# A change to a kernel

A Trainium2 kernel in Tile. Each change is traced through the code before it is run; then its result is given, and at the end why.

## The inputs

From the reference program:

~~~python
D_MODEL = 1024
BATCH = 1
SEQ = 256
DEPTH = 1
HEAD_DIM_A = 64
N_HEADS_A = 8
WIDTH_A = N_HEADS_A * HEAD_DIM_A
DILATED_BRANCHES = ((128, 1), (512, 4), (2048, 16))
N_HEADS_B = 8
QK_NOPE_DIM = 64
QK_ROPE_DIM = 32
V_HEAD_DIM = 64
QK_HEAD_DIM_B = QK_NOPE_DIM + QK_ROPE_DIM
Q_LORA_RANK = 768
KV_LORA_RANK = 256
WIDTH_B = N_HEADS_B * V_HEAD_DIM
ROPE_THETA = 10000.0
MIX_WIDTH = WIDTH_A + WIDTH_B
D_FF = 4 * D_MODEL
REL_BUCKETS = 32
REL_MAX_DIST = 2048
Q_BLOCK = 128
EPS = 1e-6
IN_SPLITS = (WIDTH_A, WIDTH_A, WIDTH_A, Q_LORA_RANK, KV_LORA_RANK, QK_ROPE_DIM)
IN_WIDTH = sum(IN_SPLITS)
DEPTH_2 = 2
PLE_DIM = 256
N_HEADS = 16
HEAD_DIM = 64
ATT_DIM = N_HEADS * HEAD_DIM
NSA_KV_HEADS = 4
NSA_KV_DIM = NSA_KV_HEADS * HEAD_DIM
CMP_BLOCK = 32
CMP_STRIDE = 16
CMP_HIDDEN = 256
SEL_BLOCK = 64
SEL_TOPN = 16
WINDOW = 512
NSA_Q_BLOCK = 64
NSA_PROJ = ATT_DIM + 6 * NSA_KV_DIM + 3 * N_HEADS
MOBA_KV_HEADS = 4
MOBA_KV_DIM = MOBA_KV_HEADS * HEAD_DIM
MOBA_BLOCK = 256
def setup_inputs(seed=0):
    out = dict(first_inputs(seed))
    for name, value in second_inputs(seed + 1).items():
        if name != "x":
            out[name + "_2"] = value
    return out
def setup_inputs(seed=0):
    import zlib
    import numpy as np
    out = dict(_drawn_inputs(seed))
    spreads = {}
    factors = {'qnorm_a_g': 4.199,
     'knorm_a_g': 4.011,
     'cq_norm_g': 5.852,
     'ckv_norm_g': 3.437,
     'qnorm_b_g': 3.586,
     'knorm_b_g': 3.232,
     'ln_ple_2': 5.016,
     'a_q_norm_2': 6.274,
     'a_k_norm_2': 4.851,
     'a_ck_pos_2': 7.173,
     'kv_norm_2': 3.31,
     'k_norm_shared_2': 5.31,
     'b_q_norm_2': 5.324,
     'moe_b_group_2': 6.15,
     'moe_b_expert_2': 3.996}
    for name, (base, spread) in spreads.items():
        noise = np.random.default_rng([zlib.crc32(name.encode()), seed]).standard_normal(out[name].shape)
        drawn = base * np.exp(spread * noise) if base else spread * noise
        out[name] = jnp.asarray(drawn.astype(out[name].dtype))
    for name, factor in factors.items():
        out[name] = (out[name] * factor).astype(out[name].dtype)
    return out
~~~

## The kernel

This version passes the check below. Parts that the changes do not touch are left out, as marked.

~~~python
import math
from contextlib import ExitStack
import numpy as np
import concourse.bass as bass
import concourse.tile as tile
from concourse import mybir
from concourse._compat import with_exitstack
F32 = mybir.dt.float32
F32R = mybir.dt.float32r
BF16 = mybir.dt.bfloat16
I32 = mybir.dt.int32
AF = mybir.ActivationFunctionType
OP = mybir.AluOpType
AX = mybir.AxisListType
PSUM = bass.MemoryType.PSUM
DRAM = bass.MemoryType.DRAM
ENG = mybir.EngineType
S = 256
D = 1024
EPS = 1e-6
NEG = -1e30
FAR = 1e34
CAP = 32
STAGE = 768
NB, SB, PB = 20, 5, 8
SLOPES = [2.0 ** (-8.0 * (i + 1) / 16) for i in range(16)]
def _buckets(dist):
    dist = np.asarray(dist, dtype=np.int64)
    safe = np.maximum(dist, 1).astype(np.float32)
    large = 16 + (np.log(safe / 16) / math.log(2048 / 16) * 16).astype(np.int64)
    large = np.minimum(large, 31)
    return np.where(dist < 16, dist, large).astype(np.int32)
def _constants():
    p = np.arange(128)
    j = np.arange(256)
    parts = {}
    dist = 128 + p[:, None] - j[None, :]
    parts["ndm"] = np.where(dist >= 0, -dist, -FAR)
    parts["islope"] = np.broadcast_to(1.0 / np.asarray(SLOPES), (128, 16))
    n = np.arange(16)
    dc = np.zeros((128, 2, 16))
    for t in range(2):
        dd = (t * 128 + p)[:, None] - (16 * n + 31)[None, :]
        dc[:, t] = np.where((dd >= 0) & (n < 15)[None, :], -dd, -FAR)
    parts["slope"] = np.broadcast_to(np.asarray(SLOPES), (128, 16))
    parts["ndc"] = dc.reshape(128, 32)
    s = np.arange(128)
    parts["iota"] = np.broadcast_to(s // CAP * S + s % CAP, (128, 128))
    parts["w4"] = np.broadcast_to(np.arange(4, 0, -1), (128, 4))
    parts["w32"] = np.broadcast_to(np.arange(32, 0, -1) / 64.0, (128, 32))
    parts["kq"] = np.broadcast_to(4.0 * S * np.arange(8) + 1.0, (128, 8))
    parts["ebase"] = np.broadcast_to(float(S) * np.arange(64) % (32 * S), (128, 64))
    parts["emask"] = np.where(p[:, None] // CAP == np.arange(4)[None, :], 0.5, 0.0)
    parts["hmask"] = (p[:, None] // 16 == np.arange(8)[None, :])
    inv = 1.0 / (np.float32(10000.0) ** (np.arange(0, 32, 2, dtype=np.float32) / np.float32(32)))
    parts["inv"] = np.broadcast_to(inv.astype(np.float32), (128, 16))
    cols, off, arrs = {}, 0, []
    for k, a in parts.items():
        a = np.asarray(a, dtype=np.float32)
        cols[k] = (off, a.shape[1])
        off += a.shape[1]
        arrs.append(a)
    return np.ascontiguousarray(np.concatenate(arrs, axis=1)), cols
def _dil_constants():
    i = np.arange(384)
    d = i - 127
    ok = (d >= 0) & (d <= 255)
    dd = np.maximum(d, 0)
    oh = np.zeros((32, 384), np.float32)
    oh[_buckets(dd), i] = ok
    cnt = (dd <= 128).astype(np.int64) + (dd % 4 == 0) + (dd % 16 == 0)
    ok = ok & (cnt > 0)
    lc = np.where(ok, np.log(np.maximum(cnt, 1)), NEG)
    return oh, np.ascontiguousarray(np.broadcast_to(lc, (8, 384)).astype(np.float32))
def _sel():
    sel = np.zeros((128, 2, 128), np.float32)
    for b in range(2):
        for hh in range(8):
            for nn in range(15):
                sel[(2 * b + hh // 4) * 16 + nn, b, 16 * hh + nn] = 1.0
    return sel.reshape(128, 256)
_CONST, _COLS = _constants()
_SEL = _sel()
_TRI = np.ascontiguousarray(np.arange(128)[:, None] <= np.arange(128)[None, :]).astype(np.float32)
_OH, _LOGC = _dil_constants()
def _gain_columns(I):
    cols, off, arrs = {}, 0, []
    def add(name, a):
        nonlocal off
        cols[name] = (off, a.shape[1])
        off += a.shape[1]
        arrs.append(a)
    def wide(a):
        return a.reshape(-1, 128).T
    def pair(a):
        return np.concatenate([a, a]).reshape(128, 1)
    def rest(a):
        return np.concatenate([a[:64], np.ones(64, a.dtype)]).reshape(128, 1)
    def rows(a):
        return np.broadcast_to(a.reshape(1, -1), (128, a.size))
    add("mix", wide(I["norm_mix_g"]))
    add("cq", wide(I["cq_norm_g"]))
    add("ckv", wide(I["ckv_norm_g"]))
    add("ffn", wide(I["norm_ffn_g"]))
    add("lmix", wide(I["ln_mix_2"]))
    add("lffn", wide(I["ln_ffn_2"]))
    add("lple", wide(I["ln_ple_2"]))
    add("kvn", wide(I["kv_norm_2"]))
    add("qa", pair(I["qnorm_a_g"]))
    add("qb", rest(I["qnorm_b_g"]))
    add("aq", pair(I["a_q_norm_2"][0]))
    add("bq", pair(I["b_q_norm_2"][0]))
    add("ka", pair(I["knorm_a_g"]))
    add("kb", rest(I["knorm_b_g"]))
    for i in range(3):
        add(f"ak{i}", pair(I["a_k_norm_2"][0, i]))
    add("ksh", pair(I["k_norm_shared_2"]))
    add("ckpos", wide(I["a_ck_pos_2"]))
    add("cvpos", wide(I["a_cv_pos_2"]))
    add("ropeq", rows(I["qnorm_b_g"][64:]))
    add("ropek", rows(I["knorm_b_g"][64:]))
    for l in range(2):
        add(f"gperm{l}", I["ln_ffn_2"][l].reshape(128, 8))
        add(f"rbias{l}", rows(np.concatenate([I["moe_b_group_2"][l], I["moe_b_expert_2"][l]])))
    add("relb", np.concatenate([I["rel_bias"], np.zeros((96, 8), I["rel_bias"].dtype)]))
    wr = []
    for l in range(2):
        w = np.concatenate([I["moe_w_group_2"][l], I["moe_w_expert_2"][l]], axis=1)
        wr.append(w.reshape(8, 128, 36).transpose(1, 0, 2).reshape(128, 288))
    w2 = [I[w][0].reshape(2, 128, 64).transpose(1, 0, 2).reshape(128, 128) for w in ("a_ck_w2_2", "a_cv_w2_2")]
    return (np.ascontiguousarray(np.concatenate(arrs, axis=1)), cols, np.ascontiguousarray(np.stack(wr)),
            np.ascontiguousarray(np.concatenate(w2, axis=1)))
_SMALL_COLS = {}
class Arena:
    def __init__(self, pool, n):
        self.pool, self.t, self.kind = pool, {}, {}
        self.free = {(i, 0, 2048): i - n for i in range(n)}
        self.held = {}
        self.clock = 0
    def whole(self):
        return sum(1 for b in self.free if b[2] == 2048)
    def take(self, key, cols, dtype):
        size = 512
        while size < cols:
            size *= 2
        assert key not in self.held, key
        fit = [b for b in self.free if b[2] == 2048 or (b[2] >= size and self.kind[b[0]] == dtype)]
        assert fit, f"no room for {key}: {sorted(map(str, self.held))}"
        i, off, n = min(fit, key=lambda b: (b[2], self.free[b]))
        stamp = self.free.pop((i, off, n))
        if n == 2048:
            self.kind[i] = dtype
            self.t[i] = self.pool.tile([128, 2048], dtype, tag=f"a{i}", name=f"a{i}")
        while n > size:
            n //= 2
            self.free[(i, off + n, n)] = stamp
        self.held[key] = (i, off, n)
        return self.t[i][:, off:off + cols]
    def drop(self, key):
        i, off, n = self.held.pop(key)
        self.clock += 1
        while n < 2048:
            mate = (i, off ^ n, n)
            if mate not in self.free:
                break
            self.free.pop(mate)
            off, n = off & ~n, 2 * n
        self.free[(i, off, n)] = self.clock
class Stream:
    def __init__(self, arena, items):
        self.arena, self.items, self.ready = arena, iter(items), []
        self.limit, self.n, self.held = 0, 0, 0
        self.peek = next(self.items, None)
    def emit(self):
        key, cols, load = self.peek
        self.n += 1
        name = f"w{self.n}"
        view = self.arena.take(name, cols, F32)
        self.held += 1
        self.ready.append((key, name, load(view)))
        self.peek = next(self.items, None)
    def pump(self):
        while self.peek is not None and self.held < self.limit and self.arena.whole():
            self.emit()
    def room(self, peak):
        self.limit = NB - peak
        self.pump()
    def next(self, key):
        if not self.ready:
            self.emit()
        k, name, views = self.ready.pop(0)
        assert k == key, (k, key)
        self.pump()
        return name, views
    def drop(self, name):
        self.arena.drop(name)
        self.held -= 1
        self.pump()
    def ktiles(self, key, n):
        while n > 0:
            name, views = self.next(key)
            for v in views:
                yield v
                n -= 1
            self.drop(name)
@with_exitstack
def block_kernel(ctx, tc, I, out, stop=None):
    nc = tc.nc
    mm = nc.tensor.matmul
    V, A, G = nc.vector, nc.scalar, nc.gpsimd
    const = ctx.enter_context(tc.tile_pool(name="const", bufs=1))
    big = ctx.enter_context(tc.tile_pool(name="big", bufs=1))
    sring = ctx.enter_context(tc.tile_pool(name="sring", bufs=SB))
    pr = ctx.enter_context(tc.tile_pool(name="pr", bufs=PB))
    tiny = ctx.enter_context(tc.tile_pool(name="tiny", bufs=2))
    keep = ctx.enter_context(tc.tile_pool(name="keep", bufs=1))
    psum = ctx.enter_context(tc.tile_pool(name="psum", bufs=8, space=PSUM))
    dram = ctx.enter_context(tc.tile_pool(name="dram", bufs=1, space=DRAM))
    ctx.enter_context(tc.manual_schedule(engines={ENG.PE, ENG.SP}))
    def bank(name="bank"):
        return psum.tile([128, 512], F32, tag="bank", name=name)
    def sq2(name="sq"):
        return pr.tile([128, 512], F32, tag="sq", name=name)
    arena = Arena(big, NB)
    def take(key, shape, dtype=F32):
        n = math.prod(shape)
        v = arena.take(key, n, dtype)
        if len(shape) > 1:
            names = "abcdef"[:len(shape)]
            v = v.rearrange(f"p ({' '.join(names)}) -> p {' '.join(names)}",
                            **dict(zip(names, shape)))
        return v
    def drop(*keys):
        for k in keys:
            arena.drop(k)
        W.pump()
    def kpn(ap):
        return ap.rearrange("(k p) n -> p k n", p=128)
    def panel(key, src, per):
        nk, n = src.shape[1], src.shape[2]
        for k0 in range(0, nk, per):
            kk = min(per, nk - k0)
            def load(v, k0=k0, kk=kk):
                v = v.rearrange("p (k n) -> p k n", n=n)
                nc.sync.dma_start(v, src[:, k0:k0 + kk])
                return [v[:, i] for i in range(kk)]
            yield key, kk * n, load
    def out_panels(key, w, order=(0, 4)):
        for k0 in order:
            for c in range(2):
                yield from panel(key, w[:, k0:k0 + 4, c * 512:(c + 1) * 512], 4)
# ... lines 252 to 256 left out
                def load(v, e=e):
                    v = v.rearrange("p (a n) -> p a n", a=2)
                    for a, src in enumerate((I["moe_w_gate_2"], I["moe_w_up_2"])):
                        nc.sync.dma_start(v[:, a], src[l, e].rearrange("(p k) f -> p (k f)", k=8))
                    return v
                yield "gate_up", 2048, load
            for e in range(4 * q, 4 * q + 4, 2):
                def load(v, e=e):
                    v = v.rearrange("p (e n) -> p e n", e=2)
                    nc.sync.dma_start(v, I["moe_w_down_2"][l, e:e + 2].rearrange("e p n -> p e n"))
                    return v
# ... lines 268 to 306 left out
    cid = const.tile([128, 128], F32, name="cid")
# ... lines 308 to 310 left out
    W = Stream(arena, weights())
    small = const.tile([128, I["c_small"].shape[1]], F32, name="small")
    nc.scalar.dma_start(small, I["c_small"])
    for c in range(2):
        for t in range(2):
            nc.sync.dma_start(h[:, t, c * 512:(c + 1) * 512], I["x"][0, t * 128:(t + 1) * 128, c * 512:(c + 1) * 512])
        W.room(NB - 1 - 2 * c)
    posi = const.tile([128, 2], I32, name="posi")
    nc.sync.dma_start(posi, I["positions"].rearrange("o (t p) -> p (o t)", p=128))
    cst = const.tile([128, _CONST.shape[1]], F32, name="cst")
# ... lines 321 to 328 left out
    def C(name, rows=128):
        o, n = _COLS[name]
        return cst[:rows, o:o + n]
    def P(name, rows=128):
        o, n = _SMALL_COLS[name]
        return small[:rows, o:o + n]
    def gain(key, i=0, rows=128):
        o, _ = _SMALL_COLS[key]
        return small[:rows, o + i:o + i + 1]
    qsc = const.tile([128, 4], F32, name="qsc")
# ... lines 339 to 341 left out
    def done(name):
        if stop == name:
            for t in range(2):
                nc.sync.dma_start(out[0, t * 128:(t + 1) * 128], h[:, t])
            return True
        return False
    def drain(g):
        for _ in g:
            pass
    def weave(main, filler, ratio, due=0.0):
        for _ in main:
            due += ratio
            while due >= 1.0:
                due -= 1.0
                next(filler, None)
        drain(filler)
    def stream(main, *fills):
        due = [0.0] * len(fills)
        for i, _ in enumerate(main):
            for j, (first, rate, fill) in enumerate(fills):
                if i >= first:
                    due[j] += rate
                    while due[j] >= 1.0:
                        due[j] -= 1.0
                        next(fill, None)
        for f in fills:
            drain(f[2])
    def rest(n):
        for _ in range(n):
            yield
    def chain(*gens):
        for g in gens:
            yield from g
    def rsqrt(dst, x, n):
        f = tiny.tile([128, 2, 32], F32, tag="rs", name="rs")
# ... lines 377 to 385 left out
        b = tiny.tile([128, 32], F32, tag="rsb", name="rsb")[:, :n]
# ... lines 387 to 389 left out
    class Rstd:
        def __init__(self, name):
            self.ss = tiny.tile([128, 2, 2], F32, tag="ss", name="ss")
            self.name = name
        def add(self, c, t):
            junk = sq2("junk")
            A.activation(junk, h[:, t, c * 512:(c + 1) * 512], AF.Square, accum_out=self.ss[:, c, t:t + 1])
        def get(self):
            x = tiny.tile([128, 2], F32, tag="ssx", name="ssx")
            V.tensor_tensor(x, self.ss[:, 0], self.ss[:, 1], OP.add)
            V.tensor_scalar(x, x, 1.0 / D, EPS, OP.mult, OP.add)
            r = keep.tile([128, 2], F32, tag="r_" + self.name, name="r")
            rsqrt(r, x, 2)
            return r
    def transp2(src, f, n, b):
        for i in range(n):
            for t in range(2):
                nc.tensor.transpose(b[:, i * 256 + t * 128:i * 256 + t * 128 + 128], src(t, f + i), ident)
    def new_xt(key):
        return [take(f"{key}{i}", [8, S], F32R) for i in range(2)]
    def drop_xt(key):
        drop(f"{key}0", f"{key}1")
# ... lines 412 to 424 left out
    def hsrc(t, f):
        return h[:, t, f * 128:(f + 1) * 128]
    nsplit = [0]
    def split(wv):
        n = wv.shape[1]
        s = sring.tile([128, 1024], F32R, tag="s", name="s")
        hi, lo = s[:, :n], s[:, 512:512 + n]
        nsplit[0] += 1
        if nsplit[0] % 4 == 0:
            G.tensor_scalar(hi, wv, 1.0, 0.0, OP.mult, OP.add)
        else:
            A.copy(hi, wv)
        (G if nsplit[0] % 4 == 2 else V).tensor_tensor(lo, wv, hi.bitcast(F32), OP.subtract)
        return hi, lo
    def mm3(ps, xh, xl, hi, lo, st, sp):
        mm(ps, xh, hi, start=st, stop=False)
        mm(ps, xh, lo, start=False, stop=False)
        mm(ps, xl, hi, start=False, stop=sp)
    def acc_k(xt, k, w, ps, st, sp):
        hi, lo = split(w)
        for t in range(2):
            ts = slice(t * 128, (t + 1) * 128)
            mm3(ps[t], xt[0][:, k, ts], xt[1][:, k, ts], hi, lo, st, sp)
    late = []
    def flush():
        while late:
            late.pop(0)()
# ... lines 452 to 465 left out
    def proj(xt, key, n, after, nk=8, mid=None):
        ps = []
        def banks():
            ps.extend(bank("pj")[:, :n] for _ in range(2))
            return ps
        for k, _ in enumerate(steps_of(W.ktiles(key, nk), xt, 0, nk, banks, True, True)):
            if mid is not None and nk // 2 - 2 <= k + 1 < nk // 2:
                next(mid, None)
            yield
        late.append(lambda: after(ps))
    def proj2(specs, mid):
        ps = [[bank("pj") for _ in range(2)] for _ in specs]
        for half in range(2):
            for i, (xt, key, after) in enumerate(specs):
                st = steps_of(W.ktiles(key, 4), xt, 4 * half, 4 * half + 4, lambda: ps[i], half == 0, half == 1)
                for k, _ in enumerate(st):
                    if not half and i and k % 2:
                        next(mid, None)
                    yield
                if half:
                    late.append(lambda after=after, p=ps[i]: after(p))
    def head_ss(dst, ps, nh, hd, scale):
        sq = sq2()
        sv = sq[:, :nh * hd].rearrange("p (h d) -> p h d", d=hd)
        A.activation(sv, ps, AF.Square, scale=scale)
        V.tensor_reduce(dst, sv, AX.X, OP.add)
    nev = [0]
    class Unit:
        def __init__(self, qT, kT, bias, v0, v1, o, hb, slope=1.0, start=True, stop=True, fin=None, post=None):
            self.__dict__.update(locals())
    class Pair:
        def __init__(self, a, b, gate=None):
            self.u, self.gate = (a, b), gate
        def scores(self):
# ... lines 500 to 503 left out
            nd = tiny.tile([128, 2, 2, 2], F32, tag="nd", name="nd", bufs=5)
# ... lines 505 to 519 left out
        def turn(self):
            self.pt = []
            for p in self.p:
                b = bank("ptp")
                for i in range(3):
                    nc.tensor.transpose(b[:, i * 128:(i + 1) * 128], p[:, i * 128:(i + 1) * 128], ident)
                pt = sq2("PT")
                nev[0] += 1
                (A.copy if nev[0] % 3 else V.tensor_copy)(pt[:, 0:384], b[:, 0:384])
                self.pt.append(pt)
        def pv(self):
            for u, pt in zip(self.u, self.pt):
                mm(u.o()[u.hb:u.hb + 64, 0:256], u.v0, pt[:, 0:256], start=u.start, stop=False)
            for u, pt in zip(self.u, self.pt):
                mm(u.o()[u.hb:u.hb + 64, 128:256], u.v1, pt[:, 256:384], start=False, stop=u.stop)
            for u in self.u:
                if u.fin is not None:
                    u.fin()
            for u in self.u:
                if u.post is not None:
                    u.post()
# ... lines 541 to 555 left out
        def __init__(self, mix, idx):
            self.mix, self.idx, self.b = mix, idx, None
        def __call__(self):
            if self.b is None:
                self.b = bank("ops")
            return self.b
        def put(self):
            o = self.b[:, 0:256]
            hi, lo = self.mix[0][:, self.idx], self.mix[1][:, self.idx]
            A.copy(hi, o)
            V.tensor_tensor(lo, o, hi.bitcast(F32), OP.subtract)
    class OutProj:
        def __init__(self, mix, key, rst):
            self.mix, self.key, self.rst = mix, key, rst
            self.ps = {}
        def part(self, c, k0):
            first = c not in self.ps
            if first:
                self.ps[c] = [bank("pj") for _ in range(2)]
            for k, w in enumerate(W.ktiles(self.key, 4), k0):
                acc_k(self.mix, k, w, self.ps[c], first and k == k0, not first and k == k0 + 3)
                yield
            if not first:
                add_h(self.ps.pop(c), c, self.rst)
    def add_h(ps, c, rst):
        for t in range(2):
            hv = h[:, t, c * 512:(c + 1) * 512]
            V.tensor_tensor(hv, ps[t], hv, OP.add)
            if rst is not None:
                rst.add(c, t)
    def heads_T(dst, src, nh, width, g):
        for f in range(0, nh, 2):
            b = bank("htp")
            for i in range(2):
                for t in range(2):
                    nc.tensor.transpose(b[:width, i * 256 + t * 128:i * 256 + t * 128 + 128], src(t, f + i), ident)
            A.activation(dst[:width, f:f + 2], b[:width, :].rearrange("p (a s) -> p a s", s=S), AF.Copy, scale=g)
            yield
    class Stage:
        def __init__(self, cols):
            self.t, self.o = keep.tile([128, cols], F32, tag="stage", name="stage"), 0
        def __call__(self, *shape, dt=F32):
            n = math.prod(shape)
            v = self.t[:, self.o:self.o + n]
            self.o += n
            assert self.o <= self.t.shape[1]
            if dt != F32:
                v = v.bitcast(dt)
            if len(shape) > 1:
                names = "abcdef"[:len(shape)]
                v = v.rearrange(f"p ({' '.join(names)}) -> p {' '.join(names)}", **dict(zip(names, shape)))
            return v
    def rope(dst1, dst2, x1, x2, w, t, nh, eng):
        sh = [128, nh, 16]
        tb = [rt[:, w, i, t].unsqueeze(1).to_broadcast(sh) for i in range(4)]
        uvzy = sq2("ru")[:, 0:64 * nh].rearrange("p (a h d) -> p a h d", a=4, h=nh)
        u, v, z, y = [uvzy[:, i] for i in range(4)]
        eng.tensor_tensor(u, x1, tb[0], OP.mult)
        eng.tensor_tensor(v, x2, tb[1], OP.mult)
        eng.tensor_tensor(z, x2, tb[2], OP.mult)
        eng.tensor_tensor(y, x1, tb[3], OP.mult)
        eng.tensor_tensor(dst1, u, v, OP.subtract)
        eng.tensor_tensor(dst2, z, y, OP.add)
    def load_wr(l):
        o, _n = _SMALL_COLS["lffn"]
        w = sq2("wr")[:, 0:288].rearrange("p (k n) -> p k n", n=36)
        nc.scalar.dma_start(w, I["c_wr"][l].rearrange("p (k n) -> p k n", n=36))
        V.tensor_tensor(w, w, small[:, o + 8 * l:o + 8 * l + 8].unsqueeze(2).to_broadcast([128, 8, 36]), OP.mult)
        return w
    class Router:
        def __init__(self, l, wr):
            self.wr, self.b = wr, None
            self.xf = take("xf", [8, S])
            self.hr = [take(f"hr{i}", [2, D], F32R) for i in range(2)]
# ... lines 630 to 652 left out
    def ple_load(l):
        pv_ = sq2("ple_p").rearrange("p (t n) -> p t n", t=2)
        nc.sync.dma_start(pv_, I["p_2"][l, 0].rearrange("(t p) n -> p t n", p=128))
        return pv_
    def ple_T(pv_):
        pT = take("pT", [2, 2, S], F32R)
        b = bank("tps")
        transp2(lambda t, f: pv_[:, t, f * 128:(f + 1) * 128], 0, 2, b)
        hv, lv = [pT[:, i].rearrange("p a s -> p (a s)") for i in range(2)]
        A.copy(hv, b)
        V.tensor_tensor(lv, b, hv.bitcast(F32), OP.subtract)
        return [pT[:, 0], pT[:, 1]]
    def ple_proj(pT):
        pj = take("pj", [2, 1024])
        name, ws = W.next("ple_p")
        for c in range(2):
            ps = [bank("pj") for _ in range(2)]
            for k in range(2):
                acc_k(pT, k, ws[k][:, c * 512:(c + 1) * 512], ps, k == 0, k == 1)
                yield
            for t in range(2):
                A.copy(pj[:, t, c * 512:(c + 1) * 512], ps[t])
        W.drop(name)
        drop("pT")
        pjs.append(pj)
    pjs = []
    class Step:
        def __init__(self, d, ahead=False):
# ... lines 681 to 687 left out
            self.dT = pr.tile([128, 256], F32R, tag="sq", name="dT")
            self.ej = tiny.tile([128, 4], F32, tag="ej", name="ej", bufs=4)
            self.cs = tiny.tile([128, 2], F32, tag="cs", name="cs", bufs=4)
            self.xe = self.xet() if ahead else None
            self.yd = [self.ydt() for _ in range(2)] if ahead else []
        def xet(self):
            return sring.tile([128, 8, 128], F32, tag="s", name="xe")
        def ydt(self):
            return sring.tile([128, 2, 512], F32R, tag="s", name="yd")
        def bank(self, name):
            if not self.ahead:
                return bank(name)
            self.n += 1
            return self.banks[{"g0": 0, "g1": 1, "ex": 2, "gu": 0, "ht": 2, "y0": 1, "y1": 0}[name]]
    def new_d(n):
        return pr.tile([128, 2, n], F32R, tag="sq", name="d")
    def moe(l, router, rs):
# ... lines 705 to 711 left out
        pb = bank("pos")
        mm(pb[:, 0:64], ones_b[0:1], base_b, start=True, stop=False)
        acc = [[bank("acc") for _ in range(2)] for _ in range(2)]
        for c in range(2):
            for t in range(2):
                for i in range(2):
                    mm(acc[t][c], ident_r, hr[i][:, t, c * 512:(c + 1) * 512], start=i == 0, stop=False)
        def tl(shape, name, dt=F32):
            return st(*shape, dt=dt)
# ... lines 721 to 729 left out
        V.tensor_tensor(kg, kg, km.unsqueeze(2).to_broadcast([128, 2, 4]), OP.is_lt)
        v = tl([2, 32], "v")
        V.scalar_tensor_tensor(v.rearrange("p t (g e) -> p t g e", g=4),
                               kg.unsqueeze(3).to_broadcast([128, 2, 4, 8]), -1e30,
                               lg[:, :, 4:36].rearrange("p t (g e) -> p t g e", g=4), OP.mult, OP.add)
        m8, k8 = tl([2, 8], "m8"), tl([2, 8], "k8")
        rank, ex = tl([2, 32], "rank"), tl([2, 32], "ex")
        for t in range(2):
            V.max(m8[:, t], v[:, t])
        for t in range(2):
            V.scalar_tensor_tensor(rank[:, t], v[:, t], m8[:, t, 1:2], C("w32"), OP.is_ge, OP.mult)
        for t in range(2):
            V.scalar_tensor_tensor(rank[:, t], v[:, t], m8[:, t, 1:2], rank[:, t], OP.is_gt, OP.add)
        for t in range(2):
            V.max(k8[:, t], rank[:, t])
        Mb = st(32).bitcast(BF16).rearrange("p (t e) -> p t e", t=2)
        V.tensor_tensor(Mb, rank, k8[:, :, 1:2].to_broadcast([128, 2, 32]), OP.is_ge)
        mm(pb[:, 0:32], tri_b, Mb[:, 0], start=False, stop=False)
        mm(pb[:, 32:64], tri_b, Mb[:, 1], start=False, stop=False)
        mm(pb[:, 32:64], ones_b, Mb[:, 0], start=False, stop=True)
        mm(pb[0:32, 64:96], ones_b[:, 0:32], Mb[:, 0], start=True, stop=False)
        mm(pb[0:32, 64:96], ones_b[:, 0:32], Mb[:, 1], start=False, stop=True)
        V.tensor_tensor(rank, pb[:, 0:64].rearrange("p (t e) -> p t e", t=2), Mb, OP.mult)
        for t in range(2):
            V.max(k8[:, t], rank[:, t])
        keyq = tl([8, 4], "keyq")
        V.tensor_tensor(keyq.rearrange("p q (t a) -> p q t a", t=2), k8[:, :, 0:2].unsqueeze(1).to_broadcast([128, 8, 2, 2]),
                        C("kq").unsqueeze(2).unsqueeze(3).to_broadcast([128, 8, 2, 2]), OP.subtract)
        def pick(q, d):
            for t in range(2):
                V.tensor_scalar(d[:, t], C("iota"), keyq[:, q, 2 * t:2 * t + 1], None, OP.is_equal)
                V.scalar_tensor_tensor(d[:, t], C("iota"), keyq[:, q, 2 * t + 1:2 * t + 2], d[:, t].bitcast(F32),
                                       OP.is_equal, OP.add)
        def steps(q):
            d = new_d(256)
            ds = [d[:, :, i * 128:i * 128 + 128] for i in range(2)]
            for i in range(2):
                pick(q + i, ds[i])
            return d, [Step(v) for v in ds]
        W.room(2)
        pair, Ts = steps(0)
        cm = tl([8], "cm")
        V.tensor_reduce(cm[0:32], pb[0:32, 64:96].rearrange("p (q e) -> p q e", e=4), AX.X, OP.max)
        more_i = tl([8], "mi", I32)
        V.tensor_scalar(more_i[0:32], cm[0:32], 1.0, -1.0, OP.max, OP.add)
        V.tensor_scalar(more_i[0:32], more_i[0:32], 5, None, OP.logical_shift_right)
        eg = tl([2, 4], "eg")
        V.tensor_tensor(eg, lg[:, :, 0:4], gm.unsqueeze(2).to_broadcast([128, 2, 4]), OP.subtract)
        A.activation(eg, eg, AF.Exp)
        z = tl([2], "z")
        V.tensor_reduce(z, eg, AX.X, OP.add)
        V.tensor_tensor(ex, v, m8[:, :, 0:1].to_broadcast([128, 2, 32]), OP.subtract)
        A.activation(ex, ex, AF.Exp)
        V.tensor_tensor(ex, ex, Mb, OP.mult)
        z2 = tl([2], "z2")
        V.tensor_reduce(z2, ex, AX.X, OP.add)
        V.tensor_tensor(z, z, z2, OP.mult)
        V.reciprocal(z, z)
        for _ in range(2):
            V.tensor_tensor(z, z, r, OP.mult)
        cwr = tl([2, 8, 5], "cwr")
        V.tensor_scalar(cwr[:, :, :, 4], r.unsqueeze(2).to_broadcast([128, 2, 8]), 0.5, None, OP.mult)
        V.tensor_tensor(cwr[:, :, :, 0:4], ex.rearrange("p t (q e) -> p t q e", e=4),
                        z.unsqueeze(2).unsqueeze(3).to_broadcast([128, 2, 8, 4]), OP.mult)
        gp = P(f"gperm{l}")
        def gather(d, Ts, banks=None):
            n = 128 * len(Ts)
            m = 512 // n
            for T in Ts:
                if not T.ahead:
                    T.xe = T.xet()
            for j in range(8 // m):
                b = bank("g") if banks is None else banks[j % 2]
                for i in range(m):
                    for t in range(2):
                        for hl in range(2):
                            mm(b[:, i * n:(i + 1) * n], hr[hl][:, t, m * j + i::8], d[:, t],
                               start=t == 0 and hl == 0, stop=t == 1 and hl == 1)
                bv = b.rearrange("p (k e s) -> p k e s", k=m, e=len(Ts))
                ks = slice(m * j, m * j + m)
                for e, T in enumerate(Ts):
                    if (e if banks is None else j) == 0:
                        V.tensor_tensor(T.xe[:, ks], bv[:, :, e],
                                        gp[:, ks].unsqueeze(2).to_broadcast([128, m, 128]), OP.mult)
                    else:
                        for i in range(m):
                            A.activation(T.xe[:, m * j + i], bv[:, i, e], AF.Copy, scale=gp[:, m * j + i:m * j + i + 1])
        def slots(q, T):
            b = T.bank("ex")
            for t in range(2):
                nc.tensor.transpose(b[:, t * 128:(t + 1) * 128], T.d[:, t].bitcast(F32), ident)
            for t in range(2):
                mm(b[:, 256:261], T.d[:, t].bitcast(F32), cwr[:, t, q], start=t == 0, stop=t == 1)
            A.copy(T.dT, b[:, 0:256])
            V.tensor_tensor_reduce(out=T.ej, in0=b[:, 256:260], in1=C("emask"), scale=1.0, scalar=0.0,
                                   op0=OP.mult, op1=OP.add, accum_out=T.cs[:, 0:1])
            V.tensor_copy(T.cs[:, 1:2], b[:, 260:261])
        def gate_up(T, gu, first=False):
            b = T.bank("gu")
            for k in range(8):
                for e in range(4):
                    mm(b[32 * e:32 * e + 32, 0:256], T.xe[:, k, 32 * e:32 * e + 32],
                       gu[e][:, :, k * 128:(k + 1) * 128], start=k == 0, stop=k == 7)
            if first:
                slots(0, T)
            A.activation(T.th, b[:, 0:128], AF.Tanh, scale=T.cs[:, 1:2])
            V.scalar_tensor_tensor(T.th, T.th, 1.0, b[:, 0:128], OP.add, OP.mult)
            V.scalar_tensor_tensor(T.hd, b[:, 128:256], T.cs[:, 0:1], T.th, OP.mult, OP.mult)
        def turn(T):
            b = T.bank("ht")
            nc.tensor.transpose(b[:, 0:128], T.hd, ident)
            A.copy(T.hT, b[:, 0:128])
        def down(T, dn):
            for c in range(2):
                b = T.bank(f"y{c}")
                for e in range(4):
                    mm(b[32 * e:32 * e + 32, :], T.hT[:, 32 * e:32 * e + 32],
                       dn[e // 2][:, e % 2, c * 512:(c + 1) * 512], start=True, stop=True)
                if not T.ahead:
                    T.yd.append(T.ydt())
                A.copy(T.yd[c][:, 0], b)
                V.tensor_tensor(T.yd[c][:, 1], b, T.yd[c][:, 0].bitcast(F32), OP.subtract)
        def combine(T, last):
            for c in range(2):
                for hl in range(2):
                    for t in range(2):
                        mm(acc[t][c], T.dT[:, t * 128:(t + 1) * 128], T.yd[c][:, hl],
                           start=False, stop=last and hl == 1)
                if last:
                    for t in range(2):
                        (A.copy if t else V.tensor_copy)(h[:, t, c * 512:(c + 1) * 512], acc[t][c])
        def extra(q, gu, dn):
            n = nc.values_load(more_i[0:1, q:q + 1], min_val=0, max_val=7)
            R = Step(new_d(128), ahead=True)
            with tc.If(n > 0):
                with tc.For_i(0, n, 1):
                    V.tensor_scalar(keyq[:, q], keyq[:, q], float(CAP), None, OP.subtract)
                    pick(q, R.d)
                    gather(R.d, [R], R.banks)
                    slots(q, R)
                    gate_up(R, gu)
                    turn(R)
                    down(R, dn)
                    combine(R, False)
        nrs = Rstd(f"rp{l}")
        gather(pair, Ts)
        prev = None
        for q in range(8):
            names, gu, dn = [], [], []
            if q == 6:
                drain(ple_proj(ple_T(pv_)))
            for i in range(6):
                name, v = W.next("gate_up" if i < 4 else "down")
                names.append(name)
                (gu if i < 4 else dn).append(v)
            if q == 3:
                pv_ = ple_load(l)
            if q == 5:
                W.room(4 if l else 9)
            T = Ts.pop(0)
            ahead = q % 2 == 1 and q < 7
            if ahead:
                pair, Ts = steps(q + 1)
            gate_up(T, gu, q == 0)
            if prev is not None:
                combine(prev, False)
            extra(q, gu, dn)
            for name in names[:4]:
                W.drop(name)
            if q == 7:
                drop("hr0", "hr1")
                h = take("h", [2, D])
            turn(T)
            if ahead:
                gather(pair, Ts)
                slots(q + 1, Ts[0])
            elif Ts:
                slots(q + 1, Ts[0])
            down(T, dn)
            for name in names[4:]:
                W.drop(name)
            prev = T
        combine(T, True)
        def squares():
            for c in range(2):
                for t in range(2):
                    nrs.add(c, t)
        late.append(squares)
        return nrs
    def ple(l, rs, xt, after=None):
        rh = keep.tile([128, 2], F32, tag="rph", name="rph")
        pj = pjs.pop()
        nrs = Rstd(f"rl{l}") if l == 0 else None
        def gated(c):
            def f(ps):
                for t in range(2):
                    th = sq2("th")
                    A.activation(th, ps[t], AF.Tanh, scale=rh[:, t:t + 1])
                    V.scalar_tensor_tensor(th, th, 1.0, pj[:, t, c * 512:(c + 1) * 512], OP.add, OP.mult)
                    hv = h[:, t, c * 512:(c + 1) * 512]
                    V.scalar_tensor_tensor(hv, th, 0.5, hv, OP.mult, OP.add)
                    if nrs is not None:
                        nrs.add(c, t)
                    else:
                        nc.sync.dma_start(out[0, t * 128:(t + 1) * 128, c * 512:(c + 1) * 512], hv)
            return f
        drain(xt_feats(hsrc, 0, 4, [(xt, "lple", 8 * l)]))
        first = proj(xt, "ple_g", 512, gated(0), mid=xt_feats(hsrc, 4, 8, [(xt, "lple", 8 * l)]))
        next(first)
        V.tensor_scalar(rh, rs.get(), 0.5, None, OP.mult)
        drain(first)
        weave(proj(xt, "ple_g", 512, gated(1)), after or iter(()), 0.5, -2.0)
        flush()
        drop("pj")
        drop_xt("xg")
        return nrs
    st = Stage(STAGE)
    xt = new_xt("xt")
    rs = Rstd("r1")
    for c in range(2):
        for t in range(2):
            rs.add(c, t)
    drain(xt_feats(hsrc, 0, 4, [(xt, "mix", 0)]))
    r = rs.get()
    r2 = st(2)
    V.tensor_tensor(r2, r, r, OP.mult)
    ssx = st(8)
    cq = take("cq", [2, 768])
    def cq_done(c):
        def f(ps):
            for t in range(2):
                A.activation(cq[:, t, 384 * c:384 * (c + 1)], ps[t], AF.Copy)
                junk = sq2("junk")
                A.activation(junk[:, :384], ps[t], AF.Square, accum_out=ssx[:, 2 * c + t:2 * c + t + 1])
        return f
    drain(proj(xt, "cq", 384, cq_done(0),
               mid=xt_feats(hsrc, 4, 8, [(xt, "mix", 0)])))
    pf = tiny.tile([128, 2], F32, tag="pf", name="pf")
    V.tensor_copy(pf, posi)
    ang = st(2, 16)
    kk = st(2, 16)
    for t in range(2):
        V.tensor_scalar(ang[:, t], C("inv"), pf[:, t:t + 1], None, OP.mult)
    MAGIC = 12582912.0
    V.tensor_scalar(kk, ang, 1.0 / (2 * math.pi), MAGIC, OP.mult, OP.add)
    V.tensor_scalar(kk, kk, MAGIC, None, OP.subtract)
    two_pi = 2 * math.pi
    c1 = 6.28125
    c2 = float(np.float32(np.floor((two_pi - c1) * 2 ** 21) / 2 ** 21))
    c3 = float(np.float32(two_pi - c1 - c2))
    for cc in (c1, c2, c3):
        V.scalar_tensor_tensor(ang, kk, -cc, ang, OP.mult, OP.add)
    V.tensor_scalar(ang, ang, 3.1415925, -3.1415925, OP.min, OP.max)
    V.tensor_scalar(kk, ang, -1.0, None, OP.mult)
    V.tensor_tensor(kk, kk, ang, OP.max)
    V.tensor_scalar(kk, kk, -1.0, math.pi / 2, OP.mult, OP.add)
    sn = st(2, 16)
    cs = st(2, 16)
    A.activation(sn, ang, AF.Sin)
    A.activation(cs, kk, AF.Sin)
    rt = st(2, 4, 2, 16)
    for w in range(2):
        ro, _n = _SMALL_COLS[("ropeq", "ropek")[w]]
        g1 = small[:, ro:ro + 16].unsqueeze(1).to_broadcast([128, 2, 16])
        g2 = small[:, ro + 16:ro + 32].unsqueeze(1).to_broadcast([128, 2, 16])
        V.tensor_tensor(rt[:, w, 0], cs, g1, OP.mult)
        V.tensor_tensor(rt[:, w, 1], sn, g2, OP.mult)
        V.tensor_tensor(rt[:, w, 2], cs, g2, OP.mult)
        V.tensor_tensor(rt[:, w, 3], sn, g1, OP.mult)
    vps = bank("vps")
    mm(vps[:8, :384], P("relb", 32), oh[0:32, 0:384], start=True, stop=True)
    V.tensor_tensor(logc[0:8, 0:384], vps[:8, :384], logc[0:8, 0:384], OP.add)
    vd = dram.tile([8, 384], F32, name="vd")
    nc.scalar.dma_start(vd, logc[0:8, 0:384])
    tri_b = const.tile([128, 128], BF16, name="tri_b")
    ones_b = const.tile([128, 128], BF16, name="ones_b")
    V.tensor_copy(tri_b, tri[:, 0:128])
    V.memset(ones_b, 1.0)
    base_b = const.tile([1, 64], BF16, name="base_b")
    V.tensor_copy(base_b, C("ebase", 1))
    ident_r = const.tile([128, 128], F32R, name="ident_r")
    V.tensor_copy(ident_r, ident)
    drain(proj(xt, "cq", 384, cq_done(1)))
    ckv = take("ckv", [2, 256])
    kr = st(2, 32)
    sskr = st(2)
    def ckv_done(ps):
        for t in range(2):
            A.activation(ckv[:, t], ps[t][:, 0:256], AF.Copy)
            A.activation(kr[:, t], ps[t][:, 256:288], AF.Copy, scale=r[:, t:t + 1])
            junk = sq2("junk")
            A.activation(junk[:, :256], ps[t][:, 0:256], AF.Square, accum_out=ssx[:, 4 + t:5 + t])
            A.activation(junk[:, 256:288], ps[t][:, 256:288], AF.Square, scale=r[:, t:t + 1],
                         accum_out=sskr[:, t:t + 1])
    drain(proj(xt, "ckv", 288, ckv_done))
    qk = take("qk", [2, 2, 512])
    va = take("va", [2, 512])
    ssa = st(2, 2, 8)
    def qkv_done(c):
        def f(ps):
            for t in range(2):
                if c == 2:
                    A.activation(va[:, t], ps[t], AF.Copy, scale=r[:, t:t + 1])
                else:
                    A.activation(qk[:, c, t], ps[t], AF.Copy, scale=r[:, t:t + 1])
                    head_ss(ssa[:, c, t], ps[t].rearrange("p (h d) -> p h d", d=64), 8, 64, r[:, t:t + 1])
        return f
    qproj = proj(xt, "qa", 512, qkv_done(0))
    next(qproj)
    xr = tiny.tile([128, 4], F32, tag="xr", name="xr")
# ... lines 1040 to 1057 left out
    def uq_done(c):
        def f(ps):
            for t in range(2):
                pv_ = ps[t].rearrange("p (h d) -> p h d", d=96)
                A.activation(qbr[:, t, 4 * c:4 * c + 4], pv_, AF.Copy, scale=rqk[:, t:t + 1])
                head_ss(ssq[:, 0, t, 4 * c:4 * c + 4], pv_, 4, 96, rqk[:, t:t + 1])
        return f
# ... lines 1065 to 1084 left out
    def ukv_done():
        for c in range(2):
            for t in range(2):
                pv_ = kps[c][t].rearrange("p (h d) -> p h d", d=128)
                A.activation(kvb[:, t, 4 * c:4 * c + 4], pv_, AF.Copy, scale=rqk[:, 2 + t:3 + t])
                head_ss(ssq[:, 1, t, 4 * c:4 * c + 4], pv_[:, :, 0:64], 4, 64, rqk[:, 2 + t:3 + t])
# ... lines 1091 to 1095 left out
    xb = tiny.tile([128, 32], F32, tag="xb", name="xb")
# ... lines 1097 to 1118 left out
    xb = tiny.tile([128, 32], F32, tag="xb", name="xb")
# ... lines 1120 to 1156 left out
    def second():
        yield from vproj
        flush()
        yield from heads_T(qTa, lambda t, f: qk[:, 0, t, f * 128:(f + 1) * 128], 4, 128, qsc[:, 0:1])
        yield from heads_T(kTa, lambda t, f: qk[:, 1, t, f * 128:(f + 1) * 128], 4, 128, gain("ka"))
        W.room(10)
        drop_xt("xt")
        drop("qk")
# ... lines 1165 to 1174 left out
    rr = keep.tile([128, 2], F32, tag="rr", name="rr")
    V.tensor_tensor(rr, r, r, OP.mult)
    hids = {}
    def ff1(c, mid=None):
# ... lines 1179 to 1181 left out
        for k, w in enumerate(W.ktiles("ff1", 8)):
# ... lines 1183 to 1185 left out
            for f in range(4):
                st, sp = k == 0 and f % 2 == 0, k == 7 and f % 2 == 1
                o = bs[f // 2][:, (f % 2) * 256:(f % 2) * 256 + 256]
                fs = slice(f * 128, f * 128 + 128)
                mm(o, hi[:, fs], xt[0][:, k], start=st, stop=False)
                mm(o, hi[:, fs], xt[1][:, k], start=False, stop=False)
                mm(o, lo[:, fs], xt[0][:, k], start=False, stop=sp)
            yield
        for b in range(2):
# ... lines 1195 to 1203 left out
        def step(k, n, w):
            hi, lo = split(w[:, n * 512:n * 512 + 512])
            for t in range(2):
                ts = slice(t * 128, (t + 1) * 128)
                mm3(acc[t][n], hid[:, 0, k, ts], hid[:, 1, k, ts], hi, lo, c == 0 and k == 0, c == 7 and k == 3)
# ... lines 1209 to 1239 left out
    def qk_norm(raw, rsv, nh, eng):
        rv = raw.rearrange("p (h d) -> p h d", d=64)
        eng.tensor_tensor(rv, rv, rsv.unsqueeze(2).to_broadcast([128, nh, 64]), OP.mult)
    def head_rstd(ss, n):
        xb = tiny.tile([128, 16], F32, tag="xb64", name="xb64")
        V.tensor_scalar(xb[:, :n], ss, 1.0 / 64, EPS, OP.mult, OP.add)
        o = st(n)
        rsqrt(o, xb[:, :n], n)
        return o
# ... lines 1249 to 1255 left out
    def cv_done(ps):
        for t in range(2):
            A.activation(cvr[:, t], ps[t], AF.Copy, scale=r[:, t:t + 1])
# ... lines 1259 to 1281 left out
    def kv_done(w):
        def f(ps):
            for t in range(2):
                A.activation(kraw[:, t, w], ps[t][:, 0:256], AF.Copy, scale=r[:, t:t + 1])
                A.activation(vsw[:, t, w], ps[t][:, 256:512], AF.Copy, scale=r[:, t:t + 1])
                head_ss(ssk[:, w, t], ps[t][:, 0:256].rearrange("p (h d) -> p h d", d=64), 4, 64, r[:, t:t + 1])
        return f
    gates = st(2, 16, 3)
    def gates_T():
        name, ws = W.next("gl")
        s = sring.tile([128, 2, 8, 48], F32R, tag="s", name="s")
# ... lines 1293 to 1299 left out
        for k in range(8):
            mm(b[0:48, 0:256], s[:, 0, k], xt[0][:, k], start=k == 0, stop=False)
            mm(b[0:48, 0:256], s[:, 0, k], xt[1][:, k], start=False, stop=False)
            mm(b[0:48, 0:256], s[:, 1, k], xt[0][:, k], start=False, stop=k == 7)
        raw = sq2("gl")
        A.copy(raw[0:48, 0:256], b[0:48, 0:256])
# ... lines 1306 to 1308 left out
        rh = tiny.tile([128, 2], F32, tag="rh", name="rh")
# ... lines 1310 to 1317 left out
    def q_done(c, dst):
        def f(ps):
            for t in range(2):
                A.activation(dst[:, t], ps[t], AF.Copy, scale=r[:, t:t + 1])
                head_ss(ssn[:, c, t], ps[t].rearrange("p (h d) -> p h d", d=64), 8, 64, r[:, t:t + 1])
        return f
    def q_norm(c, qn):
        o = head_rstd(ssn[:, c].rearrange("p t h -> p (t h)"), 16)
        ov = o.rearrange("p (t h) -> p t h", t=2)
        V.tensor_tensor(ov, ov, isl[:, 8 * c:8 * c + 8].unsqueeze(1).to_broadcast([128, 2, 8]), OP.mult)
        for t in range(2):
            qk_norm(qn[:, t], ov[:, t], 8, G if t else V)
    def k_norm(w):
        o = head_rstd(ssk[:, w].rearrange("p t h -> p (t h)"), 8).rearrange("p (t h) -> p t h", t=2)
        for t in range(2):
            qk_norm(kraw[:, t, w], o[:, t], 4, V)
# ... lines 1334 to 1359 left out
    def compress():
# ... lines 1361 to 1383 left out
        ssc = tiny.tile([64, 2], F32, tag="ssc", name="ssc")
# ... lines 1385 to 1387 left out
        xc = tiny.tile([128, 1], F32, tag="xc", name="xc")
        V.memset(xc, 1.0)
        V.tensor_scalar(xc[0:64], ssc[:, 0:1], 1.0 / 64, EPS, OP.mult, OP.add)
        rc_ = tiny.tile([128, 1], F32, tag="rcc", name="rcc")
# ... lines 1392 to 1423 left out
    def cmp_scores(bl):
# ... lines 1425 to 1437 left out
        mx = tiny.tile([128, 16], F32, tag="mx", name="mx")
# ... lines 1439 to 1443 left out
        dn = tiny.tile([128, 16], F32, tag="dn", name="dn")
# ... lines 1445 to 1448 left out
    def cmp_gate(bl, pc, dn):
        dnv = dn.rearrange("p (t h) -> p t h", t=2)
        V.tensor_tensor(dnv, dnv, gates[:, :, 8 * bl:8 * bl + 8, 0], OP.mult)
        pf2 = pc.rearrange("p t h n -> p (t h) n")
        V.tensor_tensor(pf2, pf2, dn.unsqueeze(2).to_broadcast([128, 16, 16]), OP.mult)
    def cmp_turn(bl, pc):
        b = bank("ctp")
        for t in range(2):
            nc.tensor.transpose(b[:, t * 128:(t + 1) * 128], pc[:, t].rearrange("p h n -> p (h n)"), ident)
        pcT[bl] = take(f"pcT{bl}", [256])
        V.tensor_copy(pcT[bl], b[:, 0:256])
        drop(f"pc{bl}")
    mixT = new_xt("mixT")
    def nsa_pairs(bl):
        pairs = []
        for p2 in range(4):
            o = Out(mixT, 4 * bl + p2)
            for w in range(2):
                us = []
                for i in range(2):
# ... lines 1469 to 1472 left out
                    def fin(o=o, i=i, hh=hh):
                        mm(o()[64 * i:64 * i + 64, 0:256], vpad[:, bl, hh], pcT[bl], start=False, stop=True)
                    us.append(Unit(qT[bl][sl, p2], kT[sl, g, w], C("ndm"), vsw[:, 0, w, gs], vsw[:, 1, w, gs],
                                   o, 64 * i, slope=SLOPES[hd], start=w == 0, stop=False,
                                   fin=fin if w else None, post=o.put if i and w else None))
                hd = 8 * bl + 2 * p2
                pairs.append(Pair(*us, gate=gates[:, :, hd:hd + 2, 1 + w]))
        return pairs
    def compare(bl):
        pc, dn = cmp_scores(bl)
        yield from rest(4)
        cmp_gate(bl, pc, dn)
        yield from rest(2)
        cmp_turn(bl, pc)
        yield
    def kT_part(w):
        return keys_T(lambda u, i: kT[:, u::2, w], lambda t, i, f: kraw[:, t, w, f * 128:(f + 1) * 128], [gain(f"ak{w + 1}")])
# ... lines 1490 to 1523 left out
    def second():
        yield from qproj1
        flush()
        drop_xt("xt")
        q_norm(1, qn1)
        yield from rest(12)
        yield from heads_T(qT[1], lambda t, f: qn1[:, t, f * 128:(f + 1) * 128], 4, 128, qsc[:, 2:3])
        drop("qn1")
        ready.append(1)
        yield from compare(1)
    ready = []
    def until():
        while not ready:
            next(tail)
            yield
# ... lines 1539 to 1563 left out
    def ks_done(ps):
        for t in range(2):
            A.activation(kraw[:, t], ps[t], AF.Copy, scale=r[:, t:t + 1])
            head_ss(ssk[:, t], ps[t].rearrange("p (h d) -> p h d", d=64), 4, 64, r[:, t:t + 1])
    def vs_done(ps):
        for t in range(2):
            A.activation(vsh[:, t], ps[t], AF.Copy, scale=r[:, t:t + 1])
# ... lines 1571 to 1610 left out
    def rest_v():
        yield from vproj
        flush()
        drop_xt("xk")
# ... lines 1615 to 1626 left out
_INS = [
# ... lines 1628 to 1634 left out
_PACKED = {
# ... lines 1636 to 1640 left out
_OUT = ((1, S, D), "float32")
def _feed(inputs):
    packed, cols, wr, w2 = _gain_columns(inputs)
    _SMALL_COLS.update(cols)
    feed = {n: inputs[n] for n in _INS if n not in _PACKED}
    feed.update(c_small=packed, c_wr=wr, c_w2=w2, c_sel=_SEL, c_tri=_TRI, c_const=_CONST, c_oh=_OH, c_logc=_LOGC, c_ident=np.eye(128, dtype=np.float32))
    return feed
def kernel(**inputs):
    import concourse.bacc as _bacc
    from concourse.bass_utils import run_bass_kernel_spmd as _run
    nc = _bacc.Bacc("TRN2", target_bir_lowering=False, num_devices=1)
    arrays, args = {}, {}
    feed = {n: np.ascontiguousarray(inputs[n]) for n in _INS}
    feed = _feed(feed)
    for name, a in feed.items():
        arrays[f"in_{name}_dram"] = a
        args[name] = nc.dram_tensor(f"in_{name}_dram", a.shape, mybir.dt.from_np(a.dtype), kind="ExternalInput").ap()
    out = nc.dram_tensor("out_0_dram", _OUT[0], mybir.dt.from_np(np.dtype(_OUT[1])), kind="ExternalOutput").ap()
# ... lines 1659 to 1663 left out
~~~

## The check

Each version is built for the chip and then run in the instruction-level simulator with its race detector on. The run must end, and the outputs must be finite and agree with the reference within bounds. A version can fail by a data race, a semaphore race, a deadlock, NaN or inf, wrong values, a read of memory that it has not written, or a refusal by the build. The simulator fills memory that was never written with NaN and refuses most reads of bytes that still belong to an earlier tile. Tile gives a tile its slot at its first write; tiles of one tag take their slots in the order in which the code first writes them, while other ready work may be reordered; a deadlock over slots is found when the kernel is built.

## Change 1, to the kernel above

~~~diff
--- before.py
+++ after.py
@@ -22,7 +22,7 @@
 FAR = 1e34
 CAP = 32
 STAGE = 768
-NB, SB, PB = 20, 5, 8
+NB, SB, PB = 20, 4, 7
 SLOPES = [2.0 ** (-8.0 * (i + 1) / 16) for i in range(16)]
 def _buckets(dist):
     dist = np.asarray(dist, dtype=np.int64)
~~~

### Trace

1. The diff has one hunk and one line: `NB, SB, PB = 20, 5, 8` becomes `20, 4, 7`. NB stays 20, so the arena is unchanged. SB is the `bufs` of pool `sring`, whose tag "s" serves `split`, `gates_T`, `xet` and `ydt`. PB is the `bufs` of pool `pr`, whose tag "sq" serves `sq2`, `dT` and `new_d`. No shape, index or PSUM bank changes.

2. Space. An "s" tile is 1024 four-byte columns (4 KiB per partition) and an "sq" tile is 512 (2 KiB). SBUF use falls by 6 KiB per partition, so no space refusal arises.

3. Are four "s" slots enough for a plain projection? `split` writes one tile, `mm3` reads it three times for each of two `t`, then it is free. Each tile depends only on its own matmuls, so even one slot would advance. This closes.

4. `moe` holds "s" tiles for longer. A non-ahead Step gets `xe` in `gather`, last read by `gate_up`. Its two `yd` tiles are written in `down` and last read in `combine`. R in `extra` takes one `xe` and two `yd`, used only inside the `If` block.

5. First trips. Before q=0, `gather(pair, Ts)` writes xe0 and xe1: 2 live. At q=0 `gate_up` ends xe0, then `extra` needs 3 for R beside xe1: 4 of 4. After the block, `down` writes two yd0 beside xe1: 3 live. At q=1 `gate_up` ends xe1, `combine(prev)` ends yd0, and R takes 3. Then `gather` writes xe2 and xe3, and `down` writes two yd1: 4 of 4. At q=2, `gate_up` ends xe2 and `combine` ends both yd1 before R takes 3 beside xe3: again 4. These trips fit exactly.

6. Middle trip q=5. `ahead = q % 2 == 1 and q < 7` is true, so `steps(6)` makes T6 and T7. `gather(pair, Ts)` writes xe6 and xe7, then `down(T5)` writes two yd5 tiles, and `prev = T`. Live "s" tiles at the end of q=5: xe6, xe7, yd5[0], yd5[1]. That is 4 of 4.

7. Trip q=6. Does anything take an "s" tile before one of those four ends? The body opens with `if q == 6: drain(ple_proj(ple_T(pv_)))`, ahead of `gate_up(T, gu, q == 0)` and `combine(prev, False)`. `ple_proj` calls `acc_k`, whose first line is `hi, lo = split(w)`, and `split` writes `sring.tile([128, 1024], F32R, tag="s", name="s")`. That is a fifth tile while four are live. With SB=5 it had exactly one slot; with SB=4 it has none.

8. Could the scheduler move the releasing work forward? xe6 is last read by the matmuls of `gate_up(T6)`, xe7 by those of `gate_up(T7)`, and the yd5 tiles by the matmuls of `combine(prev)`. All run on PE, and `tc.manual_schedule(engines={ENG.PE, ENG.SP})` names PE as kept in written order. The matmuls of `ple_proj` stand before them there and need `hi` and `lo`, which need the slot. The loop is: split write waits for a slot, the slot waits for `gate_up` or `combine`, and these wait behind the `ple_proj` matmuls.

9. Could the split get its slot before yd5 or xe7? Tiles of one tag are first written in code order, and all four come earlier in the code. Giving it a slot early is excluded. The cycle does not depend on engine timing.

10. Tag "sq" with 7 slots. At q=6 the `new_d` tile of pair 6/7, `dT` tiles and temporaries are live, but the lines of `Step.__init__` giving `th`, `hd` and `hT` are partly left out, as is `scores`. No total can be formed, so PB=7 stays undecided. A shortage there would also be a slot wait, not wrong data.

11. The tail, q=7: xe7 ends in `gate_up`, yd6 in `combine`, and R takes 3; this fits. Only the q=6 place exceeds the count.

12. Weighing. Slot reuse is ordered by tile dependencies, so the smaller pools bring no race or stale value. The certain fault is the fifth "s" tile at q=6, wanted by `ple_proj` while xe6, xe7 and two yd5 tiles are held for PE work written later. The forecast is a slot deadlock found when the kernel is built.

Verdict before the run: it deadlocks (chance of passing: 3 in 100).

### Result

The version deadlocked.

~~~text
DeadlockException: Deadlock detected!
Tile s_6880 (needed by I-6881, InstTensorCopy from kernel.py::436) is waiting for a slot of tag 's' (without tag= or offset=, a tile's tag is its name) of pool 'sring' (bufs=4); all of that tag's slots are held by xe_6795, xe_6796, yd_6858, yd_6866.
If the tiles on a line above must be live at the same time, raise bufs= for their tag or give some of them another tag.
  line 1659, in kernel: with tile.TileContext(nc) as tc:
~~~

## Trying a fix

Step 7 found it: `s_6880` is the `split` tile of `ple_proj` at q=6, and `xe_6795`, `xe_6796`, `yd_6858`, `yd_6866` fill `bufs=4`. A repair must place `ple_proj` where these are not live: after `extra` at q=5, in unchanged weight order.

~~~diff
--- before.py
+++ after.py
@@ -877,6 +877,4 @@
         for q in range(8):
             names, gu, dn = [], [], []
-            if q == 6:
-                drain(ple_proj(ple_T(pv_)))
             for i in range(6):
                 name, v = W.next("gate_up" if i < 4 else "down")
@@ -897,4 +895,6 @@
             for name in names[:4]:
                 W.drop(name)
+            if q == 5:
+                drain(ple_proj(ple_T(pv_)))
             if q == 7:
                 drop("hr0", "hr1")
~~~

After `extra` at q=5 no "s" tile is live, so `split` has four slots; `ple_p` still comes between the two trips' weights. The arena is the risk: `W.room(4)` allows 16 stream blocks, beside two for `hr0` and `hr1`, leaving two for `pT` and `pj`, an exact fit. No "sq" tile is added and `pv_` ends earlier, but seven slots may still fall short in left-out code. Chance of passing: 82 in 100.

The patched version passed the check.

The run confirms that four "s" and seven "sq" slots suffice once `ple_proj` runs at q=5; it was not run on a chip. The patch cures the fault for the check and keeps both cuts. It moves the PE work of `ple_proj` from the head of q=6 into q=5, after `extra`, and so holds `pj` from there on. The forecast's arena count and its place for `ple_p` rest on left-out lines, such as part of `weights` and the drops of `xf` and `h`; the limit of 16 is that of `l` at 1, while `W.room(9)` allows 11 at `l` at 0. The pass shows that the arena and the weight order hold. "A repair must place" is too strong: `SB` at 5 would also supply the slot, at the cost of that cut.

## Why change 1 failed

The rule that decides it is in the check's text: tiles of one tag are first written in code order. The `split` tile can therefore not take its slot before the four earlier ones, and `tc.manual_schedule` keeps the PE work that would end them behind the matmuls that need the `split` tile. In the original kernel `SB` at 5 kept one slot beside the four held tiles, enough for each `split` of `ple_proj` in turn.

On a chip. The build stops while the instructions are being ordered, so no program exists and nothing reaches a chip.

The trace in hindsight. Steps 6 to 8 decided it, and they hold: the count of four held tiles, the fifth request in `split` and the cycle on PE. Step 3 leans on `steps_of`, whose definition is not printed, and step 11's "Only the q=6 place" on uses of the tag such as `ff1`, which is partly left out. The patched version keeps `SB` at 4 and passes, so no other place falls short for that tag. Step 10 left the seven "sq" slots undecided; the patched version keeps `PB` at 7, and the pass settles that they are enough there.

To carry over. When a pool's `bufs` is cut, count the tiles of that tag live at each place that first writes one more, conditional work such as `ple_proj` at q=6 included. If all slots are held there, ask whether some holder's last use can run without waiting for the new tile.
